# A change to a kernel

A Trainium2 kernel in raw Bass. Each change is traced through the code before it is run; then its result is given, and at the end why.

## The inputs

From the reference program:

~~~python
D_MODEL = 1024
BATCH = 1
SEQ = 1024
DEPTH = 1
A_HEADS = 4
A_QK_DIM = 64
A_WIDTH = A_HEADS * 2 * A_QK_DIM
Q_BLOCK = 128
N_BUCKETS = 32
MAX_DISTANCE = 128
B_HEADS = 4
B_HEAD_DIM = 64
B_WIDTH = B_HEADS * B_HEAD_DIM
B_DECAY_LORA = 64
B_AAA_LORA = 64
B_GATE_LORA = 128
B_LNX_EPS = 64e-5
C_GROUPS = 4
C_GROUP_DIM = 64
C_WIDTH = C_GROUPS * C_GROUP_DIM
CHUNK = 128
A_COLS = 3 * A_WIDTH
B_COLS = 3 * B_WIDTH + B_DECAY_LORA + B_AAA_LORA + B_GATE_LORA
C_COLS = 2 * C_WIDTH
IN_COLS = A_COLS + B_COLS + C_COLS
MIX_WIDTH = A_WIDTH + B_WIDTH + C_WIDTH
N_EXPERTS = 64
TOP_K = 8
N_GROUPS = 8
TOPK_GROUPS = 4
EXPERTS_PER_GROUP = N_EXPERTS // N_GROUPS
D_EXPERT = 256
D_SHARED = 256
ROUTED_SCALE = 2.5
EXPERT_BLOCK = 256
RMS_EPS = 1e-6
kernel_name = 'hybrid_diffattn_rwkv7_gmlp_moe_block'
~~~

The reference program's inputs, by name, type and shape:

~~~text
x: float32 [1, 1024, 1024]
c: float32 [1, 1024]
w_ada: float32 [1, 1024, 6144]
b_ada: float32 [1, 6144]
norm_pre_mix: float32 [1, 1024]
norm_post_mix: float32 [1, 1024]
norm_pre_ffn: float32 [1, 1024]
norm_post_ffn: float32 [1, 1024]
w_in: float32 [1, 1024, 3072]
w_out: float32 [1, 1024, 1024]
rel_bias_table: float32 [32, 4]
diff_lambda: float32 [1, 4, 64]
diff_subln: float32 [1, 128]
rwkv_mu: float32 [1, 1024]
rwkv_w0: float32 [1, 256]
rwkv_w2: float32 [1, 64, 256]
rwkv_a0: float32 [1, 256]
rwkv_a2: float32 [1, 64, 256]
rwkv_g2: float32 [1, 128, 256]
rwkv_k_k: float32 [1, 256]
rwkv_k_a: float32 [1, 256]
rwkv_r_k: float32 [1, 4, 64]
rwkv_lnx_g: float32 [1, 256]
rwkv_lnx_b: float32 [1, 256]
gmlp_ln_g: float32 [1, 256]
gmlp_ln_b: float32 [1, 256]
gmlp_w_s: float32 [1, 4, 128, 128]
gmlp_b_s: float32 [1, 4, 128]
router_w: float32 [1, 1024, 64]
router_bias: float32 [1, 64]
exp_w1: float32 [1, 64, 1024, 256]
exp_w3: float32 [1, 64, 1024, 256]
exp_w2: float32 [1, 64, 256, 1024]
shared_w1: float32 [1, 1024, 256]
shared_w3: float32 [1, 1024, 256]
shared_w2: float32 [1, 256, 1024]
~~~

## The kernel

This version passes the check below. Parts that the changes do not touch are left out, as marked.

~~~python
import concourse.bass as bass
from concourse import mybir
from contextlib import ExitStack
import math
import numpy as np
F32 = mybir.dt.float32
F32R = mybir.dt.float32r
ALU = mybir.AluOpType
ACT = mybir.ActivationFunctionType
AX = mybir.AxisListType
P = 128
D = 1024
S = 1024
NT = S // P
KC = D // P
BANK = 512
# ... lines 17 to 30 left out
        self.eng, self.sem, self.n = eng, sem, 0
    def then(self, ins):
        self.n += 1
        ins.then_inc(self.sem, 1)
        self.eng.wait_ge(self.sem, self.n)
    def restart(self):
        self.eng.sem_inc(self.sem, 1)
        self.eng.sem_clear(self.sem)
        self.n = 0
def project(nc, io, dr, keep):
    COLS = [A_COLS + B_COLS, A_COLS, A_COLS + BANK, 2 * AW, 0, AW]
    Z, PB0, PB1, V, Q, K = range(6)
    UNITS = 8
    RING = 6
# ... lines 45 to 47 left out
    with ExitStack() as ctx:
        sb = lambda n, s, dt=F32: ctx.enter_context(nc.sbuf_tensor(n, s, dt))
        spent = keep["spent"]
        def sem(n):
            spent.append(ctx.enter_context(nc.semaphore(n)))
            return spent[-1]
# ... lines 54 to 58 left out
        w_low = [nc.alloc_sbuf_tensor_at(f"w_in_low{j}", [P, KC, BANK], F32R, offset=w_at + j * KC * BANK * 4) for j in range(2)]
# ... lines 60 to 69 left out
        bank = [ctx.enter_context(nc.psum_tensor(f"pbank{n}", [P, BANK], F32)) for n in range(8)]
        ps_s, ps_m = bank[6], bank[7]
        flat = lambda x: x[:].rearrange("p a b -> p (a b)")
# ... lines 73 to 78 left out
        ident, upper, eps = keep["ident"], keep["upper"], keep["eps"]
        stack_in, consts_in = sem("stack_in"), sem("consts_in")
# ... lines 81 to 86 left out
        x_rstd, xn_ready, x_mm, hT_high, hT_low = sem("x_rstd"), sem("xn_ready"), sem("x_mm"), sem("hT_high_done"), sem("hT_low_done")
# ... lines 88 to 93 left out
        act_step, dve_step = sem("act_step"), sem("dve_step")
        w_view = io["w_in"][0].rearrange("(k p) n -> p k n", p=P)
        pieces = [slice(2 * i, 2 * i + 2) for i in range(4)]
        block = ctx.enter_context(nc.Block())
# ... lines 98 to 138 left out
        def _(pool):
            pool.wait_ge(x_mm, KC)
            for n in range(2 * KC):
                if n >= 2:
                    pool.wait_ge(ada_sum, KC + n - 1)
                r = n % KC
                pool.dma_start(ada_slot[n % 2], io["w_ada"][0][r * P:(r + 1) * P, HALF * (1 + n // KC):HALF * (2 + n // KC)]).then_inc(slot_in[n % 2], 16)
# ... lines 146 to 368 left out
N_BUCKETS, MAX_DISTANCE = 32, 128
# ... lines 370 to 375 left out
        self.sem, self.names, self.n = sem, names, len(names)
# ... lines 377 to 379 left out
    def done(self, ins, name):
        assert self.names[self.built % self.n] == name, (name, self.names[self.built % self.n])
        self.built += 1
        return ins.then_inc(self.sem, 1)
    def wait(self, eng, turn, name):
        eng.wait_ge(self.sem, turn * self.n + self.n + self.names.index(name) + 1)
# ... lines 386 to 389 left out
        sb = lambda n, s: ctx.enter_context(nc.sbuf_tensor(n, s, F32))
        sem = lambda n: ctx.enter_context(nc.semaphore(n))
        pt = lambda n, b=1: ctx.enter_context(nc.psum_tensor(n, [P, b * BANK], F32))
        ident = keep["ident"]
# ... lines 394 to 409 left out
        consts_in, table_done, rv_mm, rv_ready, rv_out, bias_in = (sem(n) for n in (
            "att_consts_in", "table_done", "rv_mm", "rv_ready", "rv_out", "bias_in"))
        lam_dot, lam_exp, gain_done, dve_step, act_step, o_out = (sem(n) for n in (
            "lam_dot", "lam_exp", "gain_done", "att_dve_step", "att_act_step", "o_out"))
# ... lines 414 to 427 left out
        block = ctx.enter_context(nc.Block())
        @block.gpsimd
        def _(pool):
            for spent in keep["spent"]:
                pool.sem_clear(spent)
# ... lines 433 to 618 left out
def rwkv(nc, io, dr, keep):
    HALF = math.exp(-0.5)
    TURNS = NT // 2
    with ExitStack() as ctx:
        sb = lambda n, s: ctx.enter_context(nc.sbuf_tensor(n, s, F32))
        sem = lambda n: ctx.enter_context(nc.semaphore(n))
        bank = [ctx.enter_context(nc.psum_tensor(f"bank{n}", [P, BANK], F32)) for n in range(8)]
        ident = keep["ident"]
# ... lines 627 to 634 left out
        lane = [Lane(sb, bank, j) for j in range(2)]
# ... lines 636 to 638 left out
        consts_in, zero_done, zero_out, pool_done, dve_step, act_step = (sem(n) for n in (
            "rwkv_consts_in", "zero_done", "zero_out", "offs_done", "rwkv_dve_step", "rwkv_act_step"))
        w_out_in = sem("w_out_in")
        mix = sem("mix_done")
        load_in, y_out = ([sem(f"{n}{j}") for j in range(2)] for n in ("pb_in", "y_out"))
        PE = Stages(sem("pe_done"), in_lanes("lr_T", "lora", "cum", "operands_T", "grams", "A", "X", "sq0", "sq1", "sq2", "sq3",
                                             "z0", "m0", "z1", "m1", "z2", "m2", "ta", "U Y state"))
        V = Stages(sem("dve_done"), in_lanes("mixed lr_args", "lr", "wa", "logw", "kk_ss", "cx", "operands", "masked", "D0",
                                             "v0", "v1", "v2", "v3", "vz0", "vm0", "vz1", "vm1", "vz2", "vm2", "Sc U state", "var", "y"))
# ... lines 648 to 651 left out
        half = lambda h: slice(64 * (h % 2), 64 * (h % 2) + 64)
# ... lines 653 to 657 left out
        block = ctx.enter_context(nc.Block())
# ... lines 659 to 680 left out
        def _(pool):
            pool.wait_ge(consts_in, 16 * 15)
            with pool.Fori(0, TURNS) as i:
                for j in range(2):
                    w = lane[j]
                    pool.wait_ge(load_in[j], i * 32 + 32)
                    pool.tensor_tensor(w.prev[:], w.prev[:], w.cur[:], ALU.subtract).then_inc(mix, 1)
                    pool.wait_ge(mix, i * 4 + 2 * j + 1)
                    pool.tensor_tensor(w.prev[:], w.prev[:], mu[:], ALU.mult).then_inc(mix, 1)
                for j in range(2):
                    w = lane[j]
                    V.wait(pool, i, f"D0.{j}")
                    PE.wait_before(pool, i, f"m2.{j}")
                    for n in range(3):
                        pool.tensor_tensor(w.O[n][:], w.A[:], mb(3 + 2 * n), ALU.mult).then_inc(pool_done, 1)
                        if n < 2:
                            pool.tensor_tensor(w.OT[n][:], w.gm[:, :, 0, :], mb(4 + 2 * n), ALU.mult).then_inc(pool_done, 1)
        @block.scalar
        def _(act):
# ... lines 700 to 777 left out
        def _(dve):
# ... lines 779 to 786 left out
            def both(op):
                for w in lane:
                    q = op(w)
                step.then(q)
# ... lines 791 to 920 left out
        def _(pe):
# ... lines 922 to 1046 left out
E, F, TOP_K, NG, TOPK_GROUPS = 64, 256, 8, 8, 4
EG = E // NG
FC = F // P
# ... lines 1050 to 1056 stand in the diff
        f = lambda n, *s: sb(f"{n}{j}", [P, *s])
        self.t0, self.t1, self.p0, self.p1 = bank[4 * j:4 * j + 4]
        self.ym, self.x, self.x2, self.h2, self.ysh = (f(n, D) for n in ("ymix_tile", "x_in", "x2_tile", "h2_tile", "y_shared"))
        self.yT, self.h2T = f("ymixT", KC, P), f("h2T", KC, P)
        self.sq = f("squares", D)
        self.st = f("norm_stats", 8)
        self.sc, self.bi, self.cand, self.left, self.sel, self.rw = (f(n, E) for n in (
# ... lines 1064 to 1075 stand in the diff
        w_r = sb("router_w", [P, KC, E])
        ws13, ws2 = sb("shared_w13", [P, 2, KC, F]), sb("shared_w2", [P, FC, D])
# ... lines 1078 to 1085 stand in the diff
        PE = Stages(sem("r_pe_done"), ["h2T.0", "route.0", "up.0", "h2T.1", "route.1", "aT.0", "up.1", "down.0", "aT.1", "down.1", "pos.0", "pos.1"])
        V = Stages(sem("r_dve_done"), in_lanes("ss xn x2 h2") + ["logit.0", "sh_arg.0", "sh_act.0", "logit.1", "aT.0", "sh_arg.1", "sh_act.1", "aT.1"]
                   + in_lanes("sel", "pos"))
        C = Stages(sem("r_act_done"), in_lanes("sq rstd rstd2 h2T", "score_exp sh_sig", "down"))
# ... lines 1090 to 1092 left out
        row = lambda n: dr["rows"][:, n * D:(n + 1) * D].partition_broadcast(P)
        kp = lambda x: x.rearrange("(k p) n -> p k n", p=P)
        rows = lambda i, j: bass.ds((i * 2 + j) * P, P)
        block = ctx.enter_context(nc.Block())
        @block.sync
        def _(sp):
            for j in range(2):
# ... lines 1100 to 1106 stand in the diff
            for dst, src in ((w_r[:], kp(io["router_w"][0])), (ws13[:, 0], kp(io["shared_w1"][0])),
# ... lines 1108 to 1115 stand in the diff
                        PE_AHEAD.wait(sp, i, f"yT.{j}")
                        sp.dma_start(lane[j].ym[:], dr["ymix"][rows(i + 1, j), :]).then_inc(ym_in[j], 16)
                for j in range(2):
                    V.wait(sp, i, f"x2.{j}")
                    sp.dma_start(dr["x2"][rows(i, j), :], lane[j].x2[:]).then_inc(x2_out[j], 16)
# ... lines 1121 to 1127 stand in the diff
            with sp.Fori(0, TURNS - 1) as i:
                turn(i, False)
# ... lines 1130 to 1143 stand in the diff
                act.copy(w.yT[:, 0:4, :], k4(w.t0[:]))
                C_AHEAD.done(act.copy(w.yT[:, 4:8, :], k4(w.t1[:])), f"yT.{j}")
            def turn(i, last):
# ... lines 1147 to 1184 left out
        def _(dve):
            step = Steps(dve, dve_step)
            tt, ts, stt = dve.tensor_tensor, dve.tensor_scalar, dve.scalar_tensor_tensor
# ... lines 1188 to 1194 stand in the diff
                    w = lane[j]
                    C.wait(dve, i, f"sq.{j}")
# ... lines 1197 to 1228 left out
                def both(op):
                    for w in lane:
                        q = op(w)
                    step.then(q)
# ... lines 1233 to 1259 left out
                V.wait(dve, i, "sel.1")
                both(lambda w: tt(w.rw[:], w.sc[:], w.sel[:], ALU.mult))
                both(lambda w: dve.tensor_reduce(w.ws[:, 0:1], w.rw[:], AX.X, ALU.add))
                both(lambda w: ts(w.ws[:, 1:2], w.ws[:, 0:1], 1e-20, None, ALU.add))
# ... lines 1264 to 1277 stand in the diff
                step.restart()
        @block.tensor
        def _(pe):
# ... lines 1281 to 1295 left out
            def turn(i, last):
# ... lines 1297 to 1356 left out
            for j in range(2):
                transpose_y(0, j)
# ... lines 1359 to 1390 stand in the diff
            step.then(dve.tensor_reduce(nblk[:], more[:], AX.X, ALU.add))
            step.then(dve.tensor_copy(nbc[:], nblk[:].to_broadcast([E, P])))
            dve.wait_ge(pe_done, 2)
# ... lines 1394 to 1452 stand in the diff
            return eng.value_load(tab[0:1, 2, E - 1:E], min_val=E, max_val=BLOCKS)
        def entry(eng, which, n, hi):
# ... lines 1455 to 1511 stand in the diff
            act.sem_inc(y_ready, 1)
            def x_copy(n):
                act.wait_ge(x_mm, n + 1)
                act.copy(xT[0][:, 0:4, :], ps_x[0][:].rearrange("p (k n) -> p k n", k=4))
# ... lines 1516 to 1522 stand in the diff
                act.wait_ge(up_mm, n + 1)
                act.activation(sg[:], ps_h[:, 0:F], ACT.Silu).then_inc(silu_done, 1)
# ... lines 1525 to 1529 left out
            with act.Fori(0, TURNS) as i:
                with act.If(nb > i * 4):
                    for j in range(4):
# ... lines 1533 to 1540 left out
                        act.copy(y[j % 2][:, BANK:], ps_y[1][:]).then_inc(y_ready, 1)
        @block.vector
# ... lines 1543 to 1591 stand in the diff
                        b = i * 4 + j
                        dve.wait_ge(at_mm, b + 1)
                        dve.wait_ge(dn_mm, b + 1)
                        dve.tensor_copy(aT[:], ps_a[:, 0:F].rearrange("p (k n) -> p k n", k=FC)).then_inc(aT_ready, 1)
# ... lines 1596 to 1621 stand in the diff
                pe.wait_ge(x_low, n + 1)
                for k in range(KC):
                    for m, (a, z) in enumerate(PASSES):
# ... lines 1625 to 1634 stand in the diff
            with pe.Fori(0, TURNS) as i:
                with pe.If(nb > i * 4):
                    for j in range(4):
                        b = i * 4 + j
                        pe.wait_ge(act_ready, b + 1)
                        for k in range(FC):
# ... lines 1641 to 1650 stand in the diff
                            for k in range(FC):
# ... lines 1652 to 1657 stand in the diff
        sem = lambda n: ctx.enter_context(nc.semaphore(n))
        AHEAD = 4
# ... lines 1660 to 1662 left out
        post_in, dve_step, act_step = sem("post_in"), sem("f_dve_step"), sem("f_act_step")
        tile_in, outs = ([sem(f"{n}{j}") for j in range(AHEAD)] for n in ("tile_in", "f_out"))
        rstd, sums = sem("f_rstd"), sem("f_sums")
        block = ctx.enter_context(nc.Block())
        @block.sync
        def _(sp):
            sp.dma_start(post[:], dr["rows"][:, 5 * D:6 * D].partition_broadcast(P)).then_inc(post_in, 16)
            with sp.Fori(0, NT // AHEAD) as i:
                for j in range(AHEAD):
                    rows = bass.ds((i * AHEAD + j) * P, P)
                    sp.wait_ge(outs[j], i * 16)
                    sp.dma_start(a[j][:], dr["acc"][rows, :]).then_inc(tile_in[j], 16)
                    sp.dma_start(x2[j][:], dr["x2"][rows, :]).then_inc(tile_in[j], 16)
        @block.scalar
        def _(act):
            load_exp_and_ln(nc, act)
            step = Steps(act, act_step)
            def store(t, j):
                act.wait_ge(sums, t + 1)
                act.dma_start(out[0][bass.ds(t * P, P), :], x2[j][:]).then_inc(outs[j], 16)
            with act.Fori(0, NT // AHEAD) as i:
                for j in range(AHEAD):
                    act.wait_ge(tile_in[j], i * 32 + 32)
                    step.then(act.activation(junk[j][:], a[j][:], ACT.Square, accum_out=st[j][:, 0:1]))
                    step.then(act.activation(st[j][:, 1:2], st[j][:, 0:1], ACT.Ln, scale=1.0 / D, bias=keep["eps"][:, 0:1]))
                    act.activation(st[j][:, 2:3], st[j][:, 1:2], ACT.Exp, scale=-0.5).then_inc(rstd, 1)
                    if j:
                        store(i * AHEAD + j - 1, j - 1)
                store(i * AHEAD + AHEAD - 1, AHEAD - 1)
                step.restart()
            for j in range(AHEAD):
                act.wait_ge(outs[j], NT // AHEAD * 16)
        @block.vector
        def _(dve):
            step = Steps(dve, dve_step)
            dve.wait_ge(post_in, 16)
            with dve.Fori(0, NT // AHEAD) as i:
                for j in range(AHEAD):
                    dve.wait_ge(rstd, i * AHEAD + j + 1)
                    step.then(dve.scalar_tensor_tensor(a[j][:], a[j][:], st[j][:, 2:3], post[:], ALU.mult, ALU.mult))
                    step.then(dve.tensor_tensor(x2[j][:], x2[j][:], a[j][:], ALU.add))
                    dve.sem_inc(sums, 1)
                step.restart()
# ... lines 1706 to 1710 left out
def constants():
# ... lines 1712 to 1714 left out
    onehot = np.zeros((N_BUCKETS + 1, 3 * P), np.float32)
# ... lines 1716 to 1722 left out
    return {
# ... lines 1724 to 1731 left out
        "c_before": f(np.broadcast_to(np.tril(np.ones((NG, NG)), -1), (P, NG, NG))),
        "c_thresholds": f(np.broadcast_to([-1] + [P * n for n in range(1, S // P)], (E, 8))),
# ... lines 1734 to 1741 stand in the diff
    with ExitStack() as ctx:
        sb = lambda n, s: ctx.enter_context(nc.sbuf_tensor(n, s, F32))
        keep = {"spent": [], "ident": sb("ident", [P, P]), "upper": sb("upper", [P, P]), "eps": sb("eps", [P, 4])}
        consts_in = ctx.enter_context(nc.semaphore("masks_in"))
        eps_done = ctx.enter_context(nc.semaphore("eps_done"))
        with nc.Block() as block:
            @block.sync
            def _(sp):
                sp.dma_start(keep["ident"][:], io["c_ident"]).then_inc(consts_in, 16)
                sp.dma_start(keep["upper"][:], io["c_upper"]).then_inc(consts_in, 16)
                sp.wait_ge(consts_in, 32)
            @block.vector
            def _(dve):
                dve.memset(keep["eps"][:, 0:1], RMS_EPS)
                dve.memset(keep["eps"][:, 1:2], LN_EPS)
                dve.memset(keep["eps"][:, 2:3], 64e-5).then_inc(eps_done, 1)
                dve.wait_ge(eps_done, 1)
        with ExitStack() as qkv:
            for n, s in (("qT", [P, AH, S]), ("kT", [P, AH, S]), ("v", [P, NT, AW])):
# ... lines 1761 to 1774 stand in the diff
        'w_in', 'w_out', 'rel_bias_table', 'diff_lambda', 'diff_subln', 'rwkv_mu', 'rwkv_w0', 'rwkv_w2', 'rwkv_a0', 'rwkv_a2',
        'rwkv_g2', 'rwkv_k_k', 'rwkv_k_a', 'rwkv_r_k', 'rwkv_lnx_g', 'rwkv_lnx_b', 'gmlp_ln_g', 'gmlp_ln_b', 'gmlp_w_s', 'gmlp_b_s',
        'router_w', 'router_bias', 'exp_w1', 'exp_w3', 'exp_w2', 'shared_w1', 'shared_w3', 'shared_w2']
def kernel(**inputs):
# ... lines 1779 to 1781 left out
    arrays, io = {}, {}
    for name, a in [(n, np.ascontiguousarray(inputs[n])) for n in _INS] + list(constants().items()):
        arrays[f"in_{name}"] = a
        io[name] = nc.dram_tensor(f"in_{name}", a.shape, mybir.dt.from_np(a.dtype), kind="ExternalInput").ap()
    out = nc.dram_tensor("out_x", (1, S, D), F32, kind="ExternalOutput").ap()
    dr = {
        "rows": nc.dram_tensor("rows", (1, 6 * D), F32).ap(),
# ... lines 1789 to 1795 stand in the diff
    build(nc, io, out, dr)
    r = run_bass_kernel_spmd(nc, [arrays], core_ids=[0])
    return r.results[0]["out_x"]
~~~

## The check

Each version is built for the chip and then run in the instruction-level simulator with its race detector on. The run must end, and the outputs must be finite and agree with the reference within bounds. A version can fail by a data race, a semaphore race, a deadlock, NaN or inf, wrong values, a read of memory that it has not written, or a refusal by the build. The simulator fills memory that was never written with NaN and refuses most reads of bytes that still belong to an earlier tile.

## Change 1, to the kernel above

~~~diff
--- before.py
+++ after.py
@@ -1050,7 +1050,9 @@
 ROUTED_SCALE = 2.5
 BLOCKS = E + (S * TOP_K - E) // P
 NB = BLOCKS + 6
-SLOTS = 4
+SLOTS, PREFETCHED = 4, 2
+W_OUT_AT = 190 * 1024
+LISTS = S // P
 DROP = -3.0e38
 class RouteLane:
     def __init__(self, sb, bank, j):
@@ -1064,12 +1066,13 @@
             "scores", "biased", "candidates", "left", "selected", "route_w"))
         self.g8 = f("group_top", NG, 8)
         self.gs, self.gr, self.gq, self.gk = f("group_score", NG), f("group_rank", NG), f("group_cmp", NG, NG), f("group_eq", NG, NG)
-        self.top, self.ws = f("top8", 8), f("weight_sum", 4)
+        self.top, self.ws, self.wt, self.ids = f("top8", 8), f("weight_sum", 4), f("weights", E), f("token_ids", 1)
+        self.dest = sb(f"list_dest{j}", [P, TOP_K], mybir.dt.int32)
         self.sg, self.acts, self.aT = f("sh_sig", F), f("sh_act", F), f("sh_actT", FC, P)
 def norm_route(nc, io, dr, keep):
     TURNS = NT // 2
     with ExitStack() as ctx:
-        sb = lambda n, s: ctx.enter_context(nc.sbuf_tensor(n, s, F32))
+        sb = lambda n, s, dt=F32: ctx.enter_context(nc.sbuf_tensor(n, s, dt))
         sem = lambda n: ctx.enter_context(nc.semaphore(n))
         bank = [ctx.enter_context(nc.psum_tensor(f"rbank{n}", [P, BANK], F32)) for n in range(8)]
         ident, w_out = keep["ident"], keep["w_out"]
@@ -1078,8 +1081,10 @@
         post, scale, shift = sb("post_scale", [P, D]), sb("scale2", [P, D]), sb("shift2", [P, D])
         e_bias = sb("router_bias", [P, E])
         ones, strict, before = sb("ones", [P, P]), sb("strict", [P, P]), sb("group_before", [P, NG, NG])
+        ids, list_at = sb("ids", [P, NT]), sb("list_at", [P, E])
         lane = [RouteLane(sb, bank, j) for j in range(2)]
-        posm, W, seen = keep["posm"], keep["W"], keep["seen"]
+        seen = keep["seen"]
+        lists_out, lists_in, W_out = [sem(f"lists_out{j}") for j in range(2)], sem("lists_prefilled"), [sem(f"weights_out{j}") for j in range(2)]
         consts_in, weights_in, zero_done, zero_out, dve_step, act_step = (sem(n) for n in (
             "r_consts_in", "r_weights_in", "r_zero_done", "r_zero_out", "r_dve_step", "r_act_step"))
         ym_in, x_in, x2_out, h2_out, acc_out = ([sem(f"{n}{j}") for j in range(2)] for n in ("ymix_in", "r_x_in", "x2_out", "h2_out", "acc_out"))
@@ -1100,7 +1105,8 @@
                 sp.dma_start(lane[j].ym[:], dr["ymix"][rows(0, j), :]).then_inc(ym_in[j], 16)
             for dst, src in ((post[:], row(2)), (scale[:], row(4)), (shift[:], row(3)),
                              (e_bias[:], io["router_bias"][0:1, :].partition_broadcast(P)),
-                             (ones[:], io["c_ones"]), (strict[:], io["c_strict"]), (before[:], io["c_before"])):
+                             (ones[:], io["c_ones"]), (strict[:], io["c_strict"]), (before[:], io["c_before"]),
+                             (ids[:], io["c_ids"]), (list_at[:], io["c_list_at"].partition_broadcast(P))):
                 sp.dma_start(dst, src).then_inc(consts_in, 16)
             for j in range(2):
                 sp.dma_start(lane[j].x[:], io["x"][0][rows(0, j), :]).then_inc(x_in[j], 16)
@@ -1108,8 +1114,13 @@
                              (ws13[:, 1], kp(io["shared_w3"][0])), (ws2[:], kp(io["shared_w2"][0]))):
                 sp.dma_start(dst, src).then_inc(weights_in, 16)
             sp.wait_ge(zero_done, 1)
-            sp.dma_start(dr["h2"][S:S + P, :], lane[0].sq[:]).then_inc(zero_out, 16)
+            sp.dma_start(dr["h2"][S:S + P, 0:D], lane[0].sq[:]).then_inc(zero_out, 16)
+            sp.dma_start(dr["h2"][S:S + P, D:], lane[0].sq[:, 0:E]).then_inc(zero_out, 16)
             sp.dma_start(dr["acc"][S:S + P, :], lane[0].sq[:]).then_inc(zero_out, 16)
+            sp.dma_start(dr["lists"], io["c_lists"]).then_inc(lists_in, 16)
+            for s in range(PREFETCHED):
+                load_up(sp, io, keep, s, s)
+                load_down(sp, io, keep, s, s)
             def turn(i, last):
                 for j in range(2):
                     if not last:
@@ -1121,7 +1132,7 @@
                     if not last:
                         sp.dma_start(lane[j].x[:], io["x"][0][rows(i + 1, j), :]).then_inc(x_in[j], 16)
                     V.wait(sp, i, f"h2.{j}")
-                    sp.dma_start(dr["h2"][rows(i, j), :], lane[j].h2[:]).then_inc(h2_out[j], 16)
+                    sp.dma_start(dr["h2"][rows(i, j), 0:D], lane[j].h2[:]).then_inc(h2_out[j], 16)
                 for j in range(2):
                     C.wait(sp, i, f"down.{j}")
                     sp.dma_start(dr["acc"][rows(i, j), :], lane[j].ysh[:]).then_inc(acc_out[j], 16)
@@ -1130,14 +1141,28 @@
             turn(TURNS - 1, True)
             for out in (*x2_out, *h2_out, *acc_out):
                 sp.wait_ge(out, 16 * TURNS)
-            sp.wait_ge(zero_out, 32)
+            sp.wait_ge(zero_out, 48)
+        @block.gpsimd
+        def _(pool):
+            flat = dr["lists"].rearrange("r (n a) -> (r n) a", a=1)
+            pool.wait_ge(lists_in, 16)
+            with pool.Fori(0, TURNS) as i:
+                for j in range(2):
+                    w = lane[j]
+                    V.wait(pool, i, f"pos.{j}")
+                    pool.dma_start(dr["h2"][rows(i, j), D:], w.wt[:]).then_inc(W_out[j], 16)
+                    for n in range(TOP_K):
+                        pool.indirect_dma_start(flat, bass.IndirectOffsetOnAxis(ap=w.dest[:, n:n + 1], axis=0), w.ids[:], None).then_inc(lists_out[j], 16)
+            for j in range(2):
+                pool.wait_ge(lists_out[j], TURNS * TOP_K * 16)
+                pool.wait_ge(W_out[j], TURNS * 16)
         @block.scalar
         def _(act):
             load_exp_and_ln(nc, act)
             step = Steps(act, act_step)
             C.start(act)
             C_AHEAD.start(act)
-            act.wait_ge(zero_out, 32)
+            act.wait_ge(zero_out, 48)
             def project_copy(i, j):
                 w = lane[j]
                 PE_AHEAD.wait(act, i, f"yT.{j}")
@@ -1188,7 +1213,7 @@
             V.start(dve)
             dve.memset(lane[0].sq[:], 0.0).then_inc(zero_done, 1)
             step.then(dve.memset(seen[:], 0.0))
-            dve.wait_ge(consts_in, 16 * 7)
+            dve.wait_ge(consts_in, 16 * 9)
             step.restart()
             def turn(i):
                 for j in range(2):
@@ -1264,14 +1289,18 @@
                 both(lambda w: dve.reciprocal(w.ws[:, 2:3], w.ws[:, 1:2]))
                 for j in range(2):
                     w = lane[j]
-                    q = ts(W[:, bass.ds(i * 2 + j, 1), :].squeeze(1), w.rw[:], w.ws[:, 2:3], ROUTED_SCALE, ALU.mult, ALU.mult)
-                step.then(q)
-                for j in range(2):
-                    w = lane[j]
-                    PE.wait(dve, i, "pos.1")
+                    dve.wait_ge(W_out[j], i * 16)
+                    dve.wait_ge(lists_out[j], i * (TOP_K * 16))
+                    ts(w.wt[:], w.rw[:], w.ws[:, 2:3], ROUTED_SCALE, ALU.mult, ALU.mult)
+                    dve.tensor_copy(w.ids[:], ids[:, bass.ds(i * 2 + j, 1)])
+                PE.wait(dve, i, "pos.1")
+                both(lambda w: tt(w.left[:], w.t0[:, 0:E], list_at[:], ALU.add))
+                both(lambda w: tt(w.left[:], w.left[:], w.sel[:], ALU.mult))
+                both(lambda w: dve.max(w.top[:], w.left[:]))
+                for j in range(2):
+                    w = lane[j]
                     step.then(tt(seen[:], seen[:], w.sel[:], ALU.add))
-                    step.then(stt(w.left[:], w.t0[:, 0:E], 1.0, w.sel[:], ALU.add, ALU.mult))
-                    V.done(ts(posm[:, bass.ds(i * 2 + j, 1), :].squeeze(1), w.left[:], -1.0, None, ALU.add), f"pos.{j}")
+                    V.done(ts(w.dest[:], w.top[:], -1.0, None, ALU.add), f"pos.{j}")
                 V.wait(dve, i, "pos.1")
             with dve.Fori(0, TURNS) as i:
                 turn(i)
@@ -1359,32 +1388,40 @@
             for j in range(2):
                 C_AHEAD.wait(pe, 0, f"yT.{j}")
                 project(0, j)
-            pe.wait_ge(consts_in, 16 * 7)
+            pe.wait_ge(consts_in, 16 * 9)
             pe.wait_ge(weights_in, 16 * 4)
             with pe.Fori(0, TURNS - 1) as i:
                 turn(i, False)
             turn(TURNS - 1, True)
 def schedule(nc, io, dr, keep):
     with ExitStack() as ctx:
-        sb = lambda n, s: ctx.enter_context(nc.sbuf_tensor(n, s, F32))
+        sb = lambda n, s, dt=F32: ctx.enter_context(nc.sbuf_tensor(n, s, dt))
         sem = lambda n: ctx.enter_context(nc.semaphore(n))
+        ps_c = ctx.enter_context(nc.psum_tensor("sched_c", [P, P], F32))
         ps_a, ps_b = (ctx.enter_context(nc.psum_tensor(n, [P, BANK], F32)) for n in ("sched_a", "sched_b"))
         ones, upper, thr, iota_b, slot_step = sb("s_ones", [P, P]), sb("s_upper", [P, P]), sb("thresholds", [E, 8]), sb("iota_b", [P, NB]), sb("slot_step", [E, P])
         cnt, more, nblk, end, ind, nbc = sb("counts", [E, 1]), sb("more", [E, 8]), sb("n_blocks", [E, 1]), sb("end", [E, 1]), sb("ended", [E, NB]), sb("nbc", [E, P])
-        over, first = sb("over", [P, NB]), sb("first", [P, NB])
-        tab, base = keep["tab"], keep["base"]
+        iota_c, empty, ident = sb("iota_c", [P, 1]), sb("empty_row", [P, 1]), keep["ident"]
+        row_f, row, rows = sb("list_row_f", [P, 1]), sb("list_row", [P, 1], mybir.dt.int32), sb("list_rows", [P, P])
+        tab, lists = keep["tab"], keep["list_ids"]
         consts_in, dve_done, pe_done = sem("s_consts_in"), sem("s_dve_done"), sem("s_pe_done")
+        row_ready, rows_in, rows_T = sem("s_row_ready"), sem("s_rows_in"), sem("s_rows_T")
         block = ctx.enter_context(nc.Block())
         @block.sync
         def _(sp):
             for dst, src in ((ones[:], io["c_ones"]), (upper[:], io["c_upper"]), (thr[:], io["c_thresholds"]),
-                             (iota_b[:], io["c_iota_b"].partition_broadcast(P)), (slot_step[:], io["c_slot_step"])):
+                             (iota_b[:], io["c_iota_b"].partition_broadcast(P)), (slot_step[:], io["c_slot_step"]),
+                             (iota_c[:], io["c_iota_c"]), (empty[:], io["c_empty"])):
                 sp.dma_start(dst, src).then_inc(consts_in, 16)
-            sp.wait_ge(consts_in, 80)
+            sp.wait_ge(consts_in, 112)
+        @block.gpsimd
+        def _(pool):
+            pool.wait_ge(row_ready, 1)
+            pool.indirect_dma_start(rows[:], None, dr["lists"], bass.IndirectOffsetOnAxis(ap=row[:], axis=0)).then_inc(rows_in, 16)
         @block.vector
         def _(dve):
             step = Steps(dve, dve_done)
-            dve.wait_ge(consts_in, 80)
+            dve.wait_ge(consts_in, 112)
             dve.wait_ge(pe_done, 1)
             step.then(dve.tensor_copy(cnt[:], ps_a[0:E, 0:1]))
             step.then(dve.tensor_scalar(more[:], thr[:], cnt[:], None, ALU.is_lt))
@@ -1394,59 +1431,63 @@
             step.then(dve.tensor_copy(end[:], ps_b[0:E, 0:1]))
             step.then(dve.tensor_scalar(ind[:], iota_b[0:E, :], end[:], None, ALU.is_ge))
             dve.wait_ge(pe_done, 3)
-            e_raw, start, slot = (ps_a[:, n * NB:(n + 1) * NB] for n in range(3))
-            step.then(dve.tensor_scalar(over[:], e_raw, E - 0.5, 4096.0, ALU.is_gt, ALU.mult))
-            step.then(dve.tensor_tensor(first[:], iota_b[:], start, ALU.subtract))
-            step.then(dve.scalar_tensor_tensor(base[:], first[:], float(P), over[:], ALU.mult, ALU.add))
-            step.then(dve.tensor_scalar(tab[0:1, 0, :], e_raw[0:1, :], E - 1.0, None, ALU.min))
-            step.then(dve.tensor_copy(tab[0:1, 1, :], slot[0:1, :]))
-            step.then(dve.tensor_copy(tab[0:1, 2, 0:E], ps_b[0:1, E:2 * E]))
+            step.then(dve.scalar_tensor_tensor(row_f[:], ps_b[:, 2 * E:2 * E + 1], float(LISTS), iota_c[:], ALU.mult, ALU.add))
+            step.then(dve.tensor_tensor(row_f[:], row_f[:], ps_b[:, 2 * E + 1:2 * E + 2], ALU.subtract))
+            dve.tensor_scalar(row[:], row_f[:], float(E * LISTS), None, ALU.min).then_inc(row_ready, 1)
+            e_raw, slot = (ps_a[:, n * NB:(n + 1) * NB] for n in range(2))
+            dve.tensor_scalar(tab[0:1, 0, :], e_raw[0:1, :], E - 1.0, None, ALU.min)
+            dve.tensor_copy(tab[0:1, 1, :], slot[0:1, :])
+            dve.tensor_copy(tab[0:1, 2, 0:E], ps_b[0:1, E:2 * E])
+            dve.tensor_scalar(tab[0:1, 3, 0:E], ps_b[0:1, E:2 * E], 4.0, None, ALU.mult)
+            dve.tensor_copy(lists[:, P:NB], empty[:].to_broadcast([P, NB - P]))
+            dve.wait_ge(rows_T, 1)
+            step.then(dve.tensor_copy(lists[:, 0:P], ps_c[:]))
         @block.tensor
         def _(pe):
             mm = pe.matmul
-            pe.wait_ge(consts_in, 80)
+            pe.wait_ge(consts_in, 112)
             mm(ps_a[0:E, 0:1], keep["seen"][:], ones[:, 0:1], start=True, stop=True).then_inc(pe_done, 1)
             pe.wait_ge(dve_done, 4)
             mm(ps_b[0:E, 0:1], upper[0:E, 0:E], nblk[:], start=True, stop=True).then_inc(pe_done, 1)
             pe.wait_ge(dve_done, 6)
             mm(ps_b[:, E:2 * E], nbc[:], upper[0:E, 0:E], start=True, stop=True)
             mm(ps_a[:, 0:NB], ones[0:E, :], ind[:], start=True, stop=True)
-            mm(ps_a[:, NB:2 * NB], nbc[:], ind[:], start=True, stop=True)
-            mm(ps_a[:, 2 * NB:3 * NB], slot_step[:], ind[:], start=True, stop=True).then_inc(pe_done, 1)
+            mm(ps_b[:, 2 * E:2 * E + 1], ind[:, 0:P], ones[0:E, 0:1], start=True, stop=True)
+            mm(ps_b[:, 2 * E + 1:2 * E + 2], ind[:, 0:P], nblk[:], start=True, stop=True)
+            mm(ps_a[:, NB:2 * NB], slot_step[:], ind[:], start=True, stop=True).then_inc(pe_done, 1)
+            pe.wait_ge(rows_in, 16)
+            pe.transpose(ps_c[:], rows[:], ident[:]).then_inc(rows_T, 1)
 def experts(nc, io, dr, keep):
     I32 = mybir.dt.int32
+    DE = D + E
     with ExitStack() as ctx:
         sb = lambda n, s, dt=F32: ctx.enter_context(nc.sbuf_tensor(n, s, dt))
         sem = lambda n: ctx.enter_context(nc.semaphore(n))
         pt = lambda n: ctx.enter_context(nc.psum_tensor(n, [P, BANK], F32))
-        ident, posm, W, tab, base = keep["ident"], keep["posm"], keep["W"], keep["tab"], keep["base"]
-        w13, w2 = sb("w13", [P, SLOTS, 2, KC, F]), sb("w2", [P, SLOTS, FC, D])
+        ident, tab, lists = keep["ident"], keep["tab"], keep["list_ids"]
+        raw = keep["w_experts"]
+        w13 = raw[:, :, 0:2 * KC * F].rearrange("p s (a k f) -> p s a k f", a=2, k=KC)
+        w2 = raw[:, :, 2 * KC * F:].rearrange("p s (k d) -> p s k d", k=FC)
         w13_s = [[sb(f"w13_{n}{j}", [P, 2, KC, F], F32R) for n in ("high", "low")] for j in range(2)]
-        iota, vals, empty = sb("iota_p", [P, P]), sb("id_and_weight", [P, NT, 4], F32R), sb("empty_row", [P, 1])
-        ids, W_high, W_low = sb("ids", [P, NT, 1]), sb("W_high", [P, NT, E], F32R), sb("W_low", [P, NT, E], F32R)
-        pcol, onehot = sb("place", [P, NT]), sb("onehot_p", [P, NT, P], F32R)
-        nid, isn = sb("list_id", [P, 4]), sb("is_empty", [P, 2])
         wslot = [sb(f"slot_w{j}", [P, 1]) for j in range(4)]
         idx = [sb(f"idx{j}", [P, 1], I32) for j in range(4)]
         sidx = [sb(f"scatter_idx{j}", [P, 1], I32) for j in range(2)]
-        xg = [sb(f"gathered{j}", [P, D]) for j in range(2)]
+        xg = [sb(f"gathered{j}", [P, DE]) for j in range(4)]
         y = [sb(f"y_rows{j}", [P, D]) for j in range(2)]
         sg, acts, aT = sb("silu_g", [P, F]), sb("act", [P, F]), sb("actT", [P, FC, P])
         xT = [sb(f"xT_{n}", [P, KC, P], F32R) for n in ("high", "low")]
         PASSES = ((0, 0), (0, 1), (1, 0))
         PIECES = [(which, slice(half * KC // 2, (half + 1) * KC // 2)) for which in range(2) for half in range(2)]
         ps_x, ps_y = [pt(f"ps_x{n}") for n in range(2)], [pt(f"ps_y{n}") for n in range(2)]
-        ps_h, ps_a, ps_l = pt("ps_h"), pt("ps_a"), pt("ps_l")
+        ps_h, ps_a = pt("ps_h"), pt("ps_a")
         held = sem("held")
-        consts_in, w_ready, dve_step = sem("e_consts_in"), sem("w_ready"), sem("e_dve_step")
+        w13_in, w2_in = keep["w13_in"], keep["w2_in"]
+        w13_ready, w2_ready, dve_step = sem("w13_ready"), sem("w2_ready"), sem("e_dve_step")
         w_high, w_low, x_low = sem("w_high"), sem("w_low"), sem("x_low")
-        piece_in = [sem(f"piece_in{n}") for n in range(3)]
-        xg_in = [sem(f"xg_in{n}") for n in range(2)]
-        onehot_ready, list_mm, idx_ready, x_mm, x_copied, up_mm, silu_done, act_ready, at_mm, aT_ready, dn_mm, y_ready, y_out, y_free = (
-            sem(n) for n in ("onehot_ready", "list_mm", "idx_ready", "x_mm", "x_copied", "up_mm", "silu_done", "act_ready",
+        xg_in = [sem(f"xg_in{n}") for n in range(4)]
+        idx_ready, x_mm, x_copied, xw_ready, up_mm, silu_done, act_ready, at_mm, aT_ready, dn_mm, y_ready, y_out, y_free = (
+            sem(n) for n in ("idx_ready", "x_mm", "x_copied", "xw_ready", "up_mm", "silu_done", "act_ready",
                              "at_mm", "aT_ready", "dn_mm", "y_ready", "e_y_out", "e_y_free"))
-        views = [io[n][0].rearrange("e (p k) f -> e p k f", p=P) for n in ("exp_w1", "exp_w3")]
-        view2 = io["exp_w2"][0].rearrange("e (p k) d -> e p k d", p=P)
         TURNS = (BLOCKS + 3) // 4
         block = ctx.enter_context(nc.Block())
         def n_blocks(eng):
@@ -1455,57 +1496,53 @@
             return eng.value_load(tab[0:1, which, bass.ds(n, 1)], min_val=0, max_val=hi)
         @block.sync
         def _(sp):
-            for dst, src in ((iota[:], io["c_iota_p"].partition_broadcast(P)), (ids[:], io["c_ids"]), (empty[:], io["c_empty"])):
-                sp.dma_start(dst, src, allow_slow_non_contiguous=True).then_inc(consts_in, 16)
-            def load(e, s, turn, after=None):
-                if s or after is not None:
-                    for n in range(3):
-                        sp.wait_ge(piece_in[n], turn * (SLOTS * 32) + s * 32)
-                    sp.sem_inc(w_ready, 1)
+            def load(e, s, turn, after):
+                if after is not None:
+                    sp.wait_ge(w_low, sp.value_load(tab[0:1, 3, bass.ds(after, 1)], min_val=4, max_val=4 * BLOCKS))
+                if after is not None or s >= PREFETCHED:
+                    load_up(sp, io, keep, e, s)
+                if after is not None or s:
+                    before = (s - 1) % SLOTS
+                    sp.wait_ge(w2_in[before], turn * 32 + (32 if s else 0))
+                    sp.sem_inc(w2_ready, 1)
                 if after is not None:
                     sp.wait_ge(dn_mm, sp.value_load(tab[0:1, 2, bass.ds(after, 1)], min_val=1, max_val=BLOCKS) + 1)
-                for n in range(6):
-                    if n >= 3:
-                        sp.wait_ge(piece_in[n % 3], turn * (SLOTS * 32) + s * 32 + 16)
-                    which, half = n // 2, n % 2
-                    if which < 2:
-                        k = slice(half * KC // 2, (half + 1) * KC // 2)
-                        sp.dma_start(w13[:, s, which, k], views[which][bass.ds(e, 1)].squeeze(0)[:, k, :]).then_inc(piece_in[n % 3], 16)
-                    else:
-                        sp.dma_start(w2[:, s, half], view2[bass.ds(e, 1)].squeeze(0)[:, half, :]).then_inc(piece_in[n % 3], 16)
+                if after is not None or s >= PREFETCHED:
+                    load_down(sp, io, keep, e, s)
+                sp.wait_ge(w13_in[s], turn * 64 + 64)
+                sp.sem_inc(w13_ready, 1)
             for s in range(SLOTS):
-                load(s, s, 0)
+                load(s, s, 0, None)
             with sp.Fori(1, E // SLOTS) as i:
                 for s in range(SLOTS):
                     load(i * SLOTS + s, s, i, i * SLOTS + s - SLOTS)
-            for n in range(3):
-                sp.wait_ge(piece_in[n], E * 32)
-            sp.sem_inc(w_ready, 1)
+            sp.wait_ge(w2_in[SLOTS - 1], E // SLOTS * 32)
+            sp.sem_inc(w2_ready, 1)
         @block.gpsimd
         def _(pool):
             nb = n_blocks(pool)
-            pool.sem_inc(y_free, 2)
+            pool.sem_inc(y_free, 1)
             def gather(n, j):
-                par = j % 2
                 pool.wait_ge(idx_ready, n + 1)
                 pool.sem_inc(held, 1)
-                pool.indirect_dma_start(xg[par][:], None, dr["h2"], bass.IndirectOffsetOnAxis(ap=idx[j][:], axis=0)).then_inc(xg_in[par], 16)
+                pool.indirect_dma_start(xg[j][:], None, dr["h2"], bass.IndirectOffsetOnAxis(ap=idx[j][:], axis=0)).then_inc(xg_in[j], 16)
             for n in range(3):
-                if n == 2:
-                    pool.wait_ge(x_mm, 1)
                 gather(n, n)
             with pool.Fori(0, TURNS) as i:
                 with pool.If(nb > i * 4):
                     for j in range(4):
                         b = i * 4 + j
-                        pool.wait_ge(x_mm, b + 2)
+                        pool.wait_ge(x_mm, b + 1)
+                        pool.wait_ge(xw_ready, b + 1)
                         gather(b + 3, (j + 3) % 4)
+                        pool.wait_ge(y_out, b * 16)
+                        pool.sem_inc(y_free, 1)
                         pool.wait_ge(y_ready, b + 2)
+                        pool.wait_ge(idx_ready, b + 5)
                         pool.sem_inc(held, 1)
                         pool.indirect_dma_start(dr["acc"], bass.IndirectOffsetOnAxis(ap=sidx[j % 2][:], axis=0), y[j % 2][:], None,
                                                 compute_op=ALU.add).then_inc(y_out, 16)
-                        pool.wait_ge(y_out, b * 16 + 16)
-                        pool.sem_inc(y_free, 1)
+            pool.wait_ge(y_out, (nb + 3) // 4 * 64)
         @block.scalar
         def _(act):
             nb = n_blocks(act)
@@ -1516,7 +1553,7 @@
                 act.copy(xT[0][:, 4:8, :], ps_x[1][:].rearrange("p (k n) -> p k n", k=4)).then_inc(x_copied, 1)
             def split(n, par):
                 e, w = entry(act, 0, n, E - 1), entry(act, 1, n, SLOTS - 1)
-                act.wait_ge(w_ready, e + 1)
+                act.wait_ge(w13_ready, e + 1)
                 for which, k in PIECES:
                     act.copy(w13_s[par][0][:, which, k], w13[:, bass.ds(w, 1), which, k].squeeze(1)).then_inc(w_high, 1)
             def silu(n):
@@ -1543,49 +1580,30 @@
         def _(dve):
             step = Steps(dve, dve_step)
             nb = n_blocks(dve)
-            dve.wait_ge(consts_in, 48)
-            def make_onehot(n, e):
-                step.then(dve.tensor_scalar(pcol[:], posm[:, :, bass.ds(e, 1)].squeeze(2), base[:, bass.ds(n, 1)], None, ALU.subtract))
-                step.then(dve.tensor_copy(vals[:, :, 1:2], W_high[:, :, bass.ds(e, 1)]))
-                step.then(dve.tensor_copy(vals[:, :, 2:3], W_low[:, :, bass.ds(e, 1)]))
-                dve.tensor_tensor(onehot[:], iota[:].unsqueeze(1).to_broadcast([P, NT, P]),
-                                  pcol[:].unsqueeze(2).to_broadcast([P, NT, P]), ALU.is_equal).then_inc(onehot_ready, 1)
-            def expert_of(n):
-                return entry(dve, 0, n, E - 1)
+            def index(n, j):
+                dve.tensor_copy(idx[j][:], lists[:, bass.ds(n, 1)]).then_inc(idx_ready, 1)
             def split_rest(n, par):
                 w = entry(dve, 1, n, SLOTS - 1)
                 for m, (which, k) in enumerate(PIECES):
                     dve.wait_ge(w_high, n * 4 + m + 1)
                     dve.tensor_tensor(w13_s[par][1][:, which, k], w13[:, bass.ds(w, 1), which, k].squeeze(1),
                                       w13_s[par][0][:, which, k], ALU.subtract).then_inc(w_low, 1)
-            def x_rest(n):
+            def x_rest(n, j):
                 dve.wait_ge(x_copied, n + 1)
                 dve.tensor_tensor(xT[1][:, 0:4, :], ps_x[0][:].rearrange("p (k n) -> p k n", k=4), xT[0][:, 0:4, :], ALU.subtract)
                 dve.tensor_tensor(xT[1][:, 4:8, :], ps_x[1][:].rearrange("p (k n) -> p k n", k=4), xT[0][:, 4:8, :], ALU.subtract).then_inc(x_low, 1)
-            def make_index(n, par):
-                dve.wait_ge(list_mm, n + 1)
-                step.then(dve.tensor_copy(nid[:, 0:3], ps_l[:, 0:3]))
-                step.then(dve.tensor_scalar(isn[:, 0:1], nid[:, 0:1], 0.0, None, ALU.is_equal))
-                step.then(dve.tensor_tensor(wslot[par][:], nid[:, 1:2], nid[:, 2:3], ALU.add))
-                step.then(dve.tensor_tensor(isn[:, 1:2], isn[:, 0:1], empty[:], ALU.mult))
-                dve.scalar_tensor_tensor(idx[par][:], nid[:, 0:1], -1.0, isn[:, 1:2], ALU.add, ALU.add).then_inc(idx_ready, 1)
-            def activate(n, par):
+                dve.tensor_copy(wslot[j][:], xg[j][:, bass.ds(entry(dve, 0, n, E - 1) + D, 1)]).then_inc(xw_ready, 1)
+            def activate(n, j):
                 dve.wait_ge(silu_done, n + 1)
-                dve.scalar_tensor_tensor(acts[:], sg[:], wslot[par][:], ps_h[:, F:2 * F], ALU.mult, ALU.mult).then_inc(act_ready, 1)
-            step.then(dve.tensor_copy(W_high[:], W[:]))
-            step.then(dve.tensor_tensor(W_low[:], W[:], W_high[:], ALU.subtract))
-            step.then(dve.tensor_copy(vals[:, :, 0:1], ids[:]))
-            step.then(dve.tensor_copy(vals[:, :, 3:4], ids[:]))
-            for n in range(3):
-                make_onehot(n, expert_of(n))
-                make_index(n, n)
-            make_onehot(3, expert_of(3))
+                dve.wait_ge(xw_ready, n + 1)
+                dve.scalar_tensor_tensor(acts[:], sg[:], wslot[j][:], ps_h[:, F:2 * F], ALU.mult, ALU.mult).then_inc(act_ready, 1)
+            for n in range(4):
+                index(n, n)
             split_rest(0, 0)
-            x_rest(0)
+            x_rest(0, 0)
             split_rest(1, 1)
             activate(0, 0)
-            x_rest(1)
-            step.restart()
+            x_rest(1, 1)
             with dve.Fori(0, TURNS) as i:
                 with dve.If(nb > i * 4):
                     for j in range(4):
@@ -1596,26 +1614,19 @@
                         dve.wait_ge(y_free, b + 1)
                         dve.wait_ge(idx_ready, b + 1)
                         step.then(dve.tensor_copy(sidx[j % 2][:], idx[j][:]))
+                        index(b + 4, j)
                         split_rest(b + 2, j % 2)
                         activate(b + 1, (j + 1) % 4)
-                        dve.wait_ge(x_mm, b + 1)
-                        make_index(b + 3, (j + 3) % 4)
-                        x_rest(b + 2)
-                        make_onehot(b + 4, expert_of(b + 4))
+                        x_rest(b + 2, (j + 2) % 4)
                     step.restart()
         @block.tensor
         def _(pe):
             nb = n_blocks(pe)
             pe.sem_inc(dn_mm, 1)
-            def list_of(n):
-                pe.wait_ge(onehot_ready, n + 1)
-                for k in range(NT):
-                    q = pe.matmul(ps_l[:, 0:4], onehot[:, k, :], vals[:, k, :], start=(k == 0), stop=(k == NT - 1))
-                q.then_inc(list_mm, 1)
-            def x_transpose(n, par, turn):
-                pe.wait_ge(xg_in[par], turn * 16 + 16)
+            def x_transpose(n, j, turn):
+                pe.wait_ge(xg_in[j], turn * 16 + 16)
                 for k in range(KC):
-                    q = pe.transpose(ps_x[k // 4][:, (k % 4) * P:(k % 4 + 1) * P], xg[par][:].rearrange("p (c k) -> p k c", k=KC)[:, k, :], ident[:])
+                    q = pe.transpose(ps_x[k // 4][:, (k % 4) * P:(k % 4 + 1) * P], xg[j][:, 0:D].rearrange("p (c k) -> p k c", k=KC)[:, k, :], ident[:])
                 q.then_inc(x_mm, 1)
             def up(n, par):
                 pe.wait_ge(w_low, n * 4 + 4)
@@ -1625,10 +1636,6 @@
                         q = pe.matmul(ps_h[:].rearrange("p (a n) -> p a n", a=2), xT[a][:, k, :], w13_s[par][z][:, :, k, :],
                                       start=(k == 0 and m == 0), stop=(k == KC - 1 and m == 2))
                 q.then_inc(up_mm, 1)
-            for n in range(3):
-                if n:
-                    pe.wait_ge(idx_ready, n)
-                list_of(n)
             x_transpose(0, 0, 0)
             up(0, 0)
             x_transpose(1, 1, 0)
@@ -1641,10 +1648,9 @@
                             q = pe.transpose(ps_a[:, k * P:(k + 1) * P], acts[:].rearrange("p (c k) -> p k c", k=FC)[:, k, :], ident[:])
                         q.then_inc(at_mm, 1)
                         up(b + 1, (j + 1) % 2)
-                        pe.wait_ge(idx_ready, b + 3)
-                        list_of(b + 3)
-                        x_transpose(b + 2, j % 2, i * 2 + 1 + j // 2)
-                        w = entry(pe, 1, b, SLOTS - 1)
+                        x_transpose(b + 2, (j + 2) % 4, i + (j + 2) // 4)
+                        e, w = entry(pe, 0, b, E - 1), entry(pe, 1, b, SLOTS - 1)
+                        pe.wait_ge(w2_ready, e + 1)
                         pe.wait_ge(aT_ready, b + 1)
                         pe.wait_ge(y_ready, b + 1)
                         for n in range(2):
@@ -1652,6 +1658,18 @@
                                 q = pe.matmul(ps_y[n][:], aT[:, k, :], w2[:, bass.ds(w, 1), k, n * BANK:(n + 1) * BANK].squeeze(1),
                                               start=(k == 0), stop=(k == FC - 1))
                         q.then_inc(dn_mm, 1)
+def load_up(eng, io, keep, e, s):
+    w13 = keep["w_experts"][:, s, 0:2 * KC * F].rearrange("p (a k f) -> p a k f", a=2, k=KC)
+    for which, name in enumerate(("exp_w1", "exp_w3")):
+        view = io[name][0].rearrange("e (p k) f -> e p k f", p=P)[bass.ds(e, 1)].squeeze(0)
+        for half in range(2):
+            k = slice(half * KC // 2, (half + 1) * KC // 2)
+            eng.dma_start(w13[:, which, k], view[:, k, :]).then_inc(keep["w13_in"][s], 16)
+def load_down(eng, io, keep, e, s):
+    w2 = keep["w_experts"][:, s, 2 * KC * F:].rearrange("p (k d) -> p k d", k=FC)
+    view = io["exp_w2"][0].rearrange("e (p k) d -> e p k d", p=P)[bass.ds(e, 1)].squeeze(0)
+    for half in range(FC):
+        eng.dma_start(w2[:, half], view[:, half, :]).then_inc(keep["w2_in"][s], 16)
 def finish(nc, io, dr, keep, out):
     with ExitStack() as ctx:
         sb = lambda n, s: ctx.enter_context(nc.sbuf_tensor(n, s, F32))
@@ -1734,8 +1752,11 @@
         "c_iota_b": f(np.arange(NB)[None, :]),
         "c_slot_step": f(np.broadcast_to([[(e + 1) % SLOTS - e % SLOTS] for e in range(E)], (E, P))),
         "c_iota_p": f(np.arange(P)[None, :]),
-        "c_ids": f((np.arange(NT)[None, :] * P + np.arange(P)[:, None] + 1)[:, :, None]),
-        "c_empty": f(S + 1 + np.arange(P)[:, None]),
+        "c_ids": f(np.arange(NT)[None, :] * P + np.arange(P)[:, None]),
+        "c_iota_c": f(np.arange(P)[:, None]),
+        "c_empty": f(S + np.arange(P)[:, None]),
+        "c_lists": f(np.broadcast_to(S + np.arange(P)[None, :], (E * LISTS + 1, P))),
+        "c_list_at": f(np.arange(E)[None, :] * S + 1),
         "c_halves": f(np.concatenate([s <= mid, s > mid], 1)),
     }
 def build(nc, io, out, dr):
@@ -1761,14 +1782,19 @@
                 keep[n] = qkv.enter_context(nc.sbuf_tensor(n, s, F32))
             project(nc, io, dr, keep)
             attend(nc, io, dr, keep)
-        for n, s in (("posm", [P, NT, E]), ("W", [P, NT, E]), ("seen", [P, E]), ("base", [P, NB])):
+        for n, s in (("seen", [P, E]), ("list_ids", [P, NB])):
             keep[n] = sb(n, s)
-        keep["tab"] = ctx.enter_context(nc.sbuf_tensor("tab", [1, 3, NB], mybir.dt.int32))
-        with nc.sbuf_tensor("w_out", [P, KC, D], F32) as keep["w_out"]:
-            rwkv(nc, io, dr, keep)
+        keep["tab"] = ctx.enter_context(nc.sbuf_tensor("tab", [1, 4, NB], mybir.dt.int32))
+        for n in ("w13_in", "w2_in"):
+            keep[n] = [ctx.enter_context(nc.semaphore(f"{n}{s}")) for s in range(SLOTS)]
+        keep["w_out"] = nc.alloc_sbuf_tensor_at("w_out", [P, KC, D], F32, offset=W_OUT_AT)
+        rwkv(nc, io, dr, keep)
+        keep["w_experts"] = nc.alloc_sbuf_tensor_at("w_experts", [P, SLOTS, 3 * KC * F], F32, offset=(nc.sbuf_base + 31) // 32 * 32)
+        with nc.sbuf_tensor("w_prefetched", [P, PREFETCHED, 3 * KC * F], F32):
             norm_route(nc, io, dr, keep)
-        schedule(nc, io, dr, keep)
-        experts(nc, io, dr, keep)
+        with nc.sbuf_tensor("w_slots", [P, SLOTS, 3 * KC * F], F32):
+            schedule(nc, io, dr, keep)
+            experts(nc, io, dr, keep)
         finish(nc, io, dr, keep, out)
 DUMP = ["rows", "pb", "ymix", "x2", "h2", "acc", "out_x"]
 _INS = ['x', 'c', 'w_ada', 'b_ada', 'norm_pre_mix', 'norm_post_mix', 'norm_pre_ffn', 'norm_post_ffn',
@@ -1789,7 +1815,8 @@
         "pb": nc.dram_tensor("pb", (S + 1, B_COLS), F32).ap(),
         "bias_by_dist": nc.dram_tensor("bias_by_dist", (AH, P, 3 * P), F32).ap(),
         "x2": nc.dram_tensor("x2", (S, D), F32).ap(),
-        "h2": nc.dram_tensor("h2", (S + P, D), F32).ap(),
+        "h2": nc.dram_tensor("h2", (S + P, D + E), F32).ap(),
+        "lists": nc.dram_tensor("lists", (E * LISTS + 1, P), F32).ap(),
         "acc": nc.dram_tensor("acc", (S + P, D), F32).ap(),
         "ymix": nc.dram_tensor("ymix", (S, D), F32).ap(),
     }
~~~

### Trace

**1. Hunks in order.**
- Constants: `PREFETCHED = 2`, `W_OUT_AT`, `LISTS = 8`.
- `RouteLane`: gains `wt`, `ids`, `dest` (int32).
- `norm_route`: drops `posm` and `W`; adds `ids`, `list_at`, `lists_out[2]`, `lists_in`, `W_out[2]`. Constants go 7 to 9 and `zero_out` 32 to 48. SP prefetches slots 0 and 1. A gpsimd block scatters ids.
- `schedule`: adds PSUM `ps_c`, a row gather and a transpose into `list_ids`; `tab` gains row 3.
- `experts`: one-hot lists are gone. Four `xg` of 1088 columns, per-slot semaphores `w13_in`/`w2_in`, new `xw_ready`, new loader.
- `constants`, `build`, DRAM: `c_ids` is zero-based, plus `c_lists` and `c_list_at`; fixed addresses for `w_out` and `w_experts`; `h2` is wider.

**2. Space in norm_route.** `w_experts` starts at the aligned `nc.sbuf_base`, where `w_prefetched` then reserves 2·24576 = 49152 B.
- Kept: 1024 + 32 + 256 + 544 + 2128 = 3984.
- Shared: 2048 + 16384 + 8192 + 12288 + 1824 = 40736.
- A lane: 20480 + 8192 + 4096 + 1536 + 3072 + about 1250, so about 38.6 KB, and two make 77248.
- Sum: 171120. Even with a 16384 B reserve below, it ends at 187504, under `W_OUT_AT` = 194560.

`w_out` ends at 227328, under 229376. If the 16 KiB descriptor scratch sat at the top, the two would collide. The Trainium skill's SBUF page gives the reserve's size but not its end, so this stays a risk. The rwkv total is left out.

**3. Space in experts.** 98304 (slots) + 65536 + 17408 (`xg`) + 8192 + 3072 + 8192 + 320 = 201024. With 3984 kept this makes 205008, under about 212,800. It fits by about 7,800 B.

**4. List positions.** `tt(w.left, w.t0[:, 0:E], list_at)` gives pos + 1024e + 1. Multiplying by `sel` leaves zero elsewhere. `dve.max` takes exactly the eight positives, and minus 1 gives `dest` = 1024e + pos. A list holds 8·128 = 1024 entries, the values stay below 2^24, and no two tokens share one. `flat` has 513·128 rows of one element, so the largest destination, 65535, is in range. Duplicate scatter indices, which the DMA page warns about, do not arise.

**5. Reuse of dest, ids and wt.** At turn i DVE waits `lists_out[j] >= i*128` and `W_out[j] >= i*16`. Pool can issue turn i only after `pos.j` of turn i. At turn 0 the wait is 0, at turn 1 it is 128 = 8·16, and at turn 3 it is 384. Each is the full total of everything issued, so early engine completions cannot fill it. Pool's final waits are 512 and 64. `pos.j` sits on the later `dest` write of the strict-FIFO Vector engine, which covers `wt` and `ids`.

**6. Is the prefill ordered before the scatters?** `pool.wait_ge(lists_in, 16)` precedes the loop. The `h2` padding is zeroed in both column ranges, three DMAs give 48, and Scalar and SP wait for 48. Nine constants match both 16·9 waits printed.

**7. Schedule semaphores.** DVE steps are cnt 1, more 2, nblk 3, nbc 4, then end 5, ind 6; PE waits 4 and 6. After `pe_done` 3, `ps_b[:, 128]` is the expert of block n and `ps_b[:, 129]` its first block. Row = 8e + n − start, clamped to 512, the all-empty row. Each of the two Vector operations has one PSUM tensor input. Columns used are 266 in `ps_a` and 130 in `ps_b`. `rows` is transposed through `ident` and copied after `rows_T`. Columns 128 to 132 come from `empty`.

**8. Could ps_c share a bank with ps_a?** `ps_c` is 512 B and is allocated first. If PSUM were packed without padding, `ps_a` would start at byte 512 of the same bank. The DVE reads `dve.tensor_scalar(tab[0:1, 0, :], e_raw...)` follow `row_ready`, and nothing orders them against PE's transpose, which needs only `rows_in`. That would be a bank collision. Whether `psum_tensor` pads to a bank is not shown. With padding the transpose has its own bank. This stays open.

**9. Small loads.** `iota_c` and `empty` are [P,1] loads without `allow_slow_non_contiguous`, which the old experts loads carried. The innermost dimension is one element and the source is contiguous; the old tuple also contained a [P, NT, 1] source. No printed line settles the builder's check.

**10. Weight loader.** An up load adds 4·16 = 64 and a down load 32.
- Turn 0, s=0: wait `w13_in[0] >= 64`, `w13_ready` 1.
- s=1: `w2_in[0] >= 32`, `w2_ready` 1.
- Turn 1, s=0: wait `w_low >= 4*end(0)`, load up, `w2_in[3] >= 32`, `w2_ready` 4, then `dn_mm >= end(0)+1`, load down, `w13_in[0] >= 128`.
- Last: `w2_in[3] >= 512`, `w2_ready` 64.

`w_low` of a block follows both Scalar's and DVE's reads of `w13`. Does the `dn_mm` wait block the up path? The split of b+2 touches at most expert e(b)+2, which needs blocks of e(b)−2, all before b. PE at b needs `w2_ready` e+1, posted before the e+1 loader's `dn_mm` wait. No cycle.

**11. Gather ring.** Gather b+3 overwrites the `xg` slot of b−1. `x_mm >= b+1` and `xw_ready >= b+1` cover the transpose and the weight copy. At b=0 slot 3 is fresh; at b=1 slot 0 needs x_mm 2 and xw_ready 2, both supplied by the prologue. PE's turn `i + (j+2)//4` gives 16 for block 2 and 32 for block 4, matching slot n%4. `index(b+4, j)` overwrites `idx[j]` after `at_mm` of b, which implies gather b landed. The last index, 131, is below 133.

**12. Weight column.** `x_rest` reads column 1024+e of at most 1087, after `x_copied`, hence after `xg_in`. `activate(b+1)` needs `xw_ready` b+2, posted by `x_rest(b+1)` one block earlier.

**13. Scatter path.** `y_free` starts at 1, and Pool at block b−1 raises it to b+1 after `y_out >= (b-1)*16`. Scatter b−2 is then complete, which frees `sidx[b%2]` and `y`. `idx_ready >= b+5` comes after the `sidx` copy. The `y_out >= b*16` wait orders successive accumulates. The final wait is 64 per executed turn. Scalar's own `y_free` wait is left out; the count's meaning is unchanged from before.

**14. Weighing.** No certain fault was found. Residual risks are PSUM packing of `ps_c`, the fixed `w_out` address, and the builder's check on narrow loads. The riskiest new access is the reuse of `xg`, closed by `pool.wait_ge(xw_ready, b + 1)` with the `x_mm` wait. The forecast is a pass.

Verdict before the run: it passes the check (chance of passing: 69 in 100).

### Result

The version passed the check. It also gave the right result on a Trainium2 chip.

## Why change 1 passed

A near version failed with a data race:

~~~text
RaceCondition: Single-core race (core 0)
READ(scatter_idx0) without proper synchronization with prior op WRITE(scatter_idx0) which is DVE instruction #1501, but this READ is only synchronized with DVE instructions through #1500.
Prior Instruction I-6698 : DVE TensorCopy wait:S[idx_ready]>=R[DVE_tmp_6691] out=[dt.int32@scatter_idx0_set:[[1, 128], [1, 1]]] in=[dt.int32@idx0_set:[[1, 128], [1, 1]]]  update:S[e_dve_step]++1
[cut]
~~~

From that version to this one:

~~~diff
--- before.py
+++ after.py
@@ -1522,5 +1522,4 @@
         def _(pool):
             nb = n_blocks(pool)
-            pool.sem_inc(y_out, 16)
             pool.sem_inc(y_free, 1)
             def gather(n, j):
@@ -1537,11 +1536,12 @@
                         pool.wait_ge(xw_ready, b + 1)
                         gather(b + 3, (j + 3) % 4)
-                        pool.wait_ge(y_out, b * 16 + 16)
+                        pool.wait_ge(y_out, b * 16)
                         pool.sem_inc(y_free, 1)
                         pool.wait_ge(y_ready, b + 2)
+                        pool.wait_ge(idx_ready, b + 5)
                         pool.sem_inc(held, 1)
                         pool.indirect_dma_start(dr["acc"], bass.IndirectOffsetOnAxis(ap=sidx[j % 2][:], axis=0), y[j % 2][:], None,
                                                 compute_op=ALU.add).then_inc(y_out, 16)
-            pool.wait_ge(y_out, nb * 16 + 16)
+            pool.wait_ge(y_out, (nb + 3) // 4 * 64)
         @block.scalar
         def _(act):
~~~

The easiest place to break is the scatter of block b, which reads `sidx[j % 2]`. DVE writes that tile only after releasing `aT_ready`, so PE's down matmul and Scalar's `y_ready` can advance before the write. `pool.wait_ge(y_ready, b + 2)` therefore does not cover it.

`pool.wait_ge(idx_ready, b + 5)` does. Four `index` calls in the prologue give 4, and `index(b + 4, j)` at block b makes the count b + 5. That call follows `step.then(dve.tensor_copy(sidx[j % 2][:], idx[j][:]))`, and `step.then` makes DVE wait until the copy has completed. So b + 5 implies that the index column is written.

The near version lacks this wait. Its message names the pair on the DVE side: I-6698, the `TensorCopy` into `scatter_idx0` (#1501), and a READ synchronized only through #1500. The reader is likely the indirect scatter, and #1500 likely the `aT` copy. Without the wait a scatter could use old row numbers; that effect on a chip is not run.

The other direction, overwriting `sidx`, is held by `y_free`: DVE at block b needs b + 1, raised by Pool at block b − 1 after `pool.wait_ge(y_out, b * 16)` with that block's number. Scatter b − 2, the last user of the tile, is then complete. The rule comes from the code's counts and the message.

The trace in hindsight. The forecast was right. Step 13 decided it: "`idx_ready >= b+5` comes after the `sidx` copy", together with its count for `y_free`. The recount agrees. Step 14 then named the `xg` reuse as the riskiest access, while the near version broke at `sidx`; step 13 had already closed that place.



The passing run and the chip result settle the open doubts for this version: the bank of `ps_c` (step 8), the fixed address of `w_out` (step 2) and the narrow `[P, 1]` loads (step 9). They do not show how PSUM is padded or where the descriptor scratch lies. Step 2 for the rwkv total and step 13 for Scalar's `y_free` wait rested on left-out lines.

To carry over. Check every operand of a scatter, the index tile included, for a wait that its last write must precede; a wait for the data rows need not cover the indices.
